# A change to a kernel

A Trainium2 kernel in raw Bass. Each change is traced through the code before it is run; then its result is given, and at the end why.

## The inputs

From the reference program:

~~~python
D_MODEL = 1024
BATCH = 1
SEQ = 256
DEPTH = 2
D_FF = 2816
HEAD_DIM_A = 64
N_HEADS_A = 8
N_KV_HEADS_A = 2
GROUP_A = N_HEADS_A // N_KV_HEADS_A
WINDOW = 128
BLOCK = 128
N_HEADS_B = 8
Q_LORA_RANK = 256
KV_LORA_RANK = 128
QK_NOPE_DIM = 64
QK_ROPE_DIM = 32
QK_DIM_B = QK_NOPE_DIM + QK_ROPE_DIM
V_DIM_B = 64
ROPE_BASE = 10000.0
WIDTH_A = N_HEADS_A * HEAD_DIM_A
WIDTH_B = N_HEADS_B * V_DIM_B
IN_SPLITS = (WIDTH_A, N_KV_HEADS_A * HEAD_DIM_A, N_KV_HEADS_A * HEAD_DIM_A,
             Q_LORA_RANK, KV_LORA_RANK, QK_ROPE_DIM, D_MODEL, D_MODEL)
IN_WIDTH = sum(IN_SPLITS)
IN_OFFSETS = tuple(int(o) for o in np.cumsum(IN_SPLITS)[:-1])
EPS = 1e-6
NEG = -1e30
kernel_name = "hybrid_swa_sink_mla_gated_macaron"
_drawn_inputs = setup_inputs
def setup_inputs(seed: int = 0) -> dict:
    key = jax.random.key(seed)
    ks = iter(jax.random.split(key, 32))
    L = DEPTH
    def w(shape, fan_in):
        return jax.random.normal(next(ks), shape, jnp.float32) * fan_in ** -0.5
    def gain(shape):
        return 1.0 + 0.02 * jax.random.normal(next(ks), shape, jnp.float32)
    x = jax.random.normal(next(ks), (BATCH, SEQ, D_MODEL), jnp.float32)
    start = jax.random.randint(next(ks), (BATCH, 1), 0, 4096, dtype=jnp.int32)
    positions = start + jnp.arange(SEQ, dtype=jnp.int32)[None, :]
    return {
        "x": x,
        "positions": positions,
        "ffn1_norm": gain((L, D_MODEL)),
        "ffn1_w_gate": w((L, D_MODEL, D_FF), D_MODEL),
        "ffn1_w_up": w((L, D_MODEL, D_FF), D_MODEL),
        "ffn1_w_down": w((L, D_FF, D_MODEL), D_FF),
        "mix_norm": gain((L, D_MODEL)),
        "w_in": w((L, D_MODEL, IN_WIDTH), D_MODEL),
        "swa_q_norm": gain((L, HEAD_DIM_A)),
        "swa_k_norm": gain((L, HEAD_DIM_A)),
        "swa_sinks": 0.5 * jax.random.normal(next(ks), (L, N_HEADS_A), jnp.float32),
        "mla_q_lora_norm": gain((L, Q_LORA_RANK)),
        "mla_w_uq": w((L, Q_LORA_RANK, N_HEADS_B * QK_DIM_B), Q_LORA_RANK),
        "mla_kv_lora_norm": gain((L, KV_LORA_RANK)),
        "mla_w_ukv": w((L, KV_LORA_RANK, N_HEADS_B * (QK_NOPE_DIM + V_DIM_B)), KV_LORA_RANK),
        "mla_q_norm": gain((L, QK_DIM_B)),
        "mla_k_norm": gain((L, QK_DIM_B)),
        "w_branch_a": w((L, WIDTH_A, D_MODEL), WIDTH_A),
        "w_branch_b": w((L, WIDTH_B, D_MODEL), WIDTH_B),
        "w_out": w((L, D_MODEL, D_MODEL), D_MODEL),
        "ffn2_norm": gain((L, D_MODEL)),
        "ffn2_w_gate": w((L, D_MODEL, D_FF), D_MODEL),
        "ffn2_w_up": w((L, D_MODEL, D_FF), D_MODEL),
        "ffn2_w_down": w((L, D_FF, D_MODEL), D_FF),
    }
def setup_inputs(seed=0):
    import zlib
    import numpy as np
    out = dict(_drawn_inputs(seed))
    spreads = {}
    factors = {'ffn1_norm': 4.458,
     'mix_norm': 6.258,
     'swa_q_norm': 8.0,
     'swa_k_norm': 8.0,
     'swa_sinks': 22.968,
     'mla_q_lora_norm': 8.0,
     'mla_kv_lora_norm': 8.0,
     'mla_q_norm': 8.0,
     'mla_k_norm': 8.0,
     'ffn2_norm': 5.159}
    for name, (base, spread) in spreads.items():
        noise = np.random.default_rng([zlib.crc32(name.encode()), seed]).standard_normal(out[name].shape)
        drawn = base * np.exp(spread * noise) if base else spread * noise
        out[name] = __import__('jax').numpy.asarray(drawn.astype(out[name].dtype))
    for name, factor in factors.items():
        out[name] = (out[name] * factor).astype(out[name].dtype)
    return out
~~~

## The kernel

This version passes the check below. Parts that the changes do not touch are left out, as marked.

~~~python
from contextlib import ExitStack
import numpy as np
import concourse.bass as bass
from concourse import mybir
F32 = mybir.dt.float32
F32R = mybir.dt.float32r
I32 = mybir.dt.int32
ALU = mybir.AluOpType
ACT = mybir.ActivationFunctionType
AX = mybir.AxisListType.X
P = 128
D_MODEL, SEQ, DEPTH, D_FF = 1024, 256, 2, 2816
TT = SEQ // P
KC = D_MODEL // P
HALF = 512
HA, DA, GA = 8, 64, 4
HB, NOPE, ROPE, VB = 8, 64, 32, 64
QKB = NOPE + ROPE
QRANK, KVRANK = 256, 128
EPS = 1e-6
NEG = -1e30
SCALE_A = DA ** -0.5
SCALE_B = float(np.float32(QKB ** -0.5))
FB = D_FF // P
GU_COLS = 2 * KC * P
DN_COLS = D_MODEL
PROJ_COLS = 512 + 128 + 128 + QRANK + KVRANK + ROPE
Q0, K0, V0, CQ0, CKV0, KR0 = 0, 512, 640, 768, 1024, 1152
UQ_COLS = HB * QKB
UKV_COLS = HB * (NOPE + VB)
MIX = ([("gate", 0)] + [("proj", k) for k in range(KC)] + [("gate", j) for j in range(1, 4)]
# ... lines 32 to 35 left out
MIX_SLOTS = 3
MIX_COLS = {"proj": PROJ_COLS, "gate": GU_COLS, "uq": UQ_COLS, "ukv": UKV_COLS, "branch": GU_COLS, "out": GU_COLS}
MIX0 = FB
FFN2_0 = FB + len(MIX)
BLOCKS = 2 * FB + len(MIX)
def at_block(kind, j):
    return MIX0 + MIX.index((kind, j))
assert FB % 2 == 0 and len(MIX) % MIX_SLOTS == 0
GATE_BANK = (0, 2, 0, 2, 3, 2, 3, 2)
A_ORDER, A_BANK = (0, 4, 1, 5, 2, 6, 3, 7), (4, 5, 6, 7, 4, 5, 6, 7)
Q_BANK, K_BANK, K_ORDER = (4, 5, 6, 7), (0, 1, 3, 7), (3, 0, 1, 2)
X_BANK = (2, 3, 4, 6, 5, 7, 2, 3)
RS_BANK = (5, 2, 5)
PROJ_GROUPS = ((0, 384), (384, 768), (768, PROJ_COLS))
PROJ_BANK = ((4, 5, 1), (6, 7, 3))
RS_STEPS = 2
A_GAIN = [SCALE_A * 2.0 ** (8.0 * (h + 1) / HA) for h in range(HA)]
TWO_PI = 2 * np.pi
TWO_PI_PARTS = (6.28125, float(np.float32(TWO_PI - 6.28125) // 2 ** -20 * 2 ** -20), 0.0)
TWO_PI_PARTS = TWO_PI_PARTS[:2] + (float(np.float32(TWO_PI - TWO_PI_PARTS[0] - TWO_PI_PARTS[1])),)
HALF_PI = float(np.float32(np.pi / 2))
PI_IN = 3.1415925
ROUND = 1.5 * 2.0 ** 23
TAB_STEPS = 7 + 2 * 11
V_STEPS = 18
SEGS = 3
class Signal:
    def __init__(self, sem, per_layer, first=0):
        self.sem, self.per_layer, self.first = sem, per_layer, first
    def at(self, layer, k):
        return layer * self.per_layer + (k + 1 + self.first)
def build(nc, x_in, pos_in, cols_in, rows_in, w_ffn, w_proj, w_gate, w_uq, w_ukv, w_branch, w_out,
          masks_in, freq_in, out):
    with ExitStack() as ctx:
        def sb(name, shape, dt=F32):
            return ctx.enter_context(nc.sbuf_tensor(name, shape, dt))
        def signal(name, per_layer, first=0):
            return Signal(ctx.enter_context(nc.semaphore(name)), per_layer, first)
# ... lines 74 to 76 left out
        raw_gu, wh_gu, wl_gu = ([w[:, i * GU_COLS:(i + 1) * GU_COLS] for i in range(2)] for w in (w_raw, w_hi, w_lo))
# ... lines 78 to 94 left out
        kTA = sb("kTA", [P, SEQ])
        qkB_PT = sb("qkB_PT", [P, 2 * TT * HB * QKB])
        qB = qkB_PT[:, 0:TT * HB * QKB].rearrange("p (t n) -> p t n", t=TT)
        kB = qkB_PT[:, TT * HB * QKB:].rearrange("p (t n) -> p t n", t=TT)
        PT = qkB_PT[:, :].rearrange("p (h n) -> p h n", h=HB)
        qTB = sb("qTB", [QKB, HB, SEQ])
        kTB = sb("kTB", [QKB, HB, SEQ])
        S = sb("S", [P, HB, SEGS * P])
        folded = S[:, :, :].rearrange("p h n -> p (h n)")[:, 4 * HALF:6 * HALF].rearrange("p (b s n) -> p b s n", b=2, s=2)
        oTh = sb("oTh", [P, 8, SEQ], F32R)
        oTl = sb("oTl", [P, 8, SEQ], F32R)
        SG = sb("SG", [P, KC, 2 * SEQ])
        ident = sb("ident", [P, P])
        maskA = sb("maskA", [P, SEGS * P])
        maskB = sb("maskB", [P, SEGS * P])
        negdist = maskA
        posk_i = sb("posk_i", [P, SEQ], I32)
        posk = S[:, 0, 0:SEQ]
        posq_i = sb("posq_i", [P, TT], I32)
        posq = sb("posq", [P, TT])
        turn = sb("turn", [P, 2, TT * 16])
        trig = sb("trig", [P, 2, TT, 16])
        cols = sb("cols", [P, 7 + 3 * KC])
        rows = sb("rows", [P, 2 * ROPE + HA])
        cg = sb("cg", [P, 2, TT, ROPE])
# ... lines 120 to 141 left out
        ps = ctx.enter_context(nc.psum_tensor("ps", [P, 8, HALF], F32))
        raw_gu_in = [signal(f"raw_gu_in{i}", 16 * FB) for i in range(2)]
# ... lines 144 to 148 left out
        lo_gu = signal("lo_gu", BLOCKS, 2)
# ... lines 150 to 165 left out
        g_low = signal("g_low", 2 * FB)
        u_low = signal("u_low", 2 * FB)
        gate_sum = signal("gate_sum", 2 * FB)
        up_sum = signal("up_sum", 2 * FB)
        silu_done = signal("silu_done", 2 * FB)
        prod_done = signal("prod_done", 2 * FB)
        a_hi = signal("a_hi", 2 * FB)
        a_lo = signal("a_lo", 2 * FB)
        acc_done = signal("acc_done", 3 * 3)
        small_in = signal("small_in", 16)
        rows_in_done = signal("rows_in_done", 16)
        x_in_done = [signal(f"x_in_done{h}", 0) for h in range(2)]
        start_in = [signal(f"start_in{i}", 0) for i in range(4)]
        start_hi = signal("start_hi", 0)
        start_lo = signal("start_lo", 0)
        third_hi = signal("third_hi", 0)
        ident_in = signal("ident_in", 0)
        table_in = signal("table_in", 0)
        tab = signal("tab", 0)
        trig_done = signal("trig_done", 1)
        half_set = signal("half_set", 0)
        silu_ready = signal("silu_ready", 0)
        out_done = signal("out_done", 0)
        proj_act = signal("proj_act", 6)
        tanh_done = signal("tanh_done", KC)
# ... lines 191 to 227 left out
        def pt_copied(l, br, h):
            sig = (pt_act, pt_dve)[(br + h // 4) % 2]
            return sig.sem, sig.at(l, br * 4 + h % 4)
# ... lines 231 to 239 left out
        def start_cols(i):
            c = (i % 2) * KC * P + (i // 2) * HALF
            return slice(c, c + HALF)
        block = ctx.enter_context(nc.Block())
        @block.sync
        def _(sp):
            sp.dma_start(ident[:, :], masks_in[0, :, 0:P]).then_inc(ident_in.sem, 16)
            x_tokens = x_in.rearrange("b (t p) d -> p (b t) d", p=P)
            def load_x(h):
                part = slice(h * HALF, (h + 1) * HALF)
                sp.dma_start(x[:, :, part], x_tokens[:, :, part]).then_inc(x_in_done[h].sem, 16)
            def load_piece(i):
                sem = start_in[i].sem if i < 3 else raw_gu_in[0].sem
                sp.dma_start(raw_gu[0][:, start_cols(i)], w_ffn[0, :, start_cols(i)]).then_inc(sem, 16)
            load_x(0)
            load_piece(0)
            load_x(1)
            load_piece(1)
            load_piece(2)
            load_piece(3)
            for s, sem in enumerate((start_in[3].sem, raw_gu_in[1].sem)):
                part = slice(s * KC * P, (s + 1) * KC * P)
                sp.dma_start(raw_gu[1][:, part], w_ffn[1, :, part]).then_inc(sem, 16)
            def load_mix(l, k):
                kind, j = MIX[k]
# ... lines 265 to 267 left out
                if k < 2:
                    sp.wait_ge(lo_gu.sem, lo_gu.at(l, FB - 2 + k))
                elif k == 2:
                    sp.wait_ge(lo_d.sem, lo_d.at(l, FB - 1))
                else:
                    sp.wait_ge(lo_gu.sem, lo_gu.at(l, MIX0 + k - MIX_SLOTS))
                sp.dma_start(mix_raw[k % MIX_SLOTS][:, 0:MIX_COLS[kind]], src[l * count + j])\
                  .then_inc(mix_in[k % MIX_SLOTS].sem, 16)
            def load_small(l):
                sp.dma_start(cols[:, :], cols_in[l]).then_inc(small_in.sem, 16)
                sp.dma_start(rows[:, :], rows_in[l:l + 1, :].to_broadcast([P, 2 * ROPE + HA])).then_inc(rows_in_done.sem, 16)
            def load_gu(row, b):
                sp.dma_start(raw_gu[b], w_ffn[row, :, 0:GU_COLS]).then_inc(raw_gu_in[b].sem, 16)
            def load_d(row, b):
                sp.dma_start(raw_d[b], w_ffn[row, :, GU_COLS:]).then_inc(raw_d_in[b].sem, 16)
            def load_ffn_first(l, w):
                for b in range(2):
                    if w == 1:
                        sp.wait_ge(lo_gu.sem, lo_gu.at(l, MIX0 + OUT + 1 + b))
                    elif l > 0:
                        sp.wait_ge(lo_gu.sem, lo_gu.at(l - 1, FFN2_0 + FB - 2 + b))
                    if l + w > 0:
                        load_gu((2 * l + w) * FB + b, b)
                if l == 0 and w == 0:
                    load_d(0, 0)
                    sp.wait_ge(lo_gu.sem, lo_gu.at(0, 0))
                    load_gu(2, 0)
                    load_d(1, 1)
                    return
                for b in range(2):
                    if w == 1:
                        sp.wait_ge(lo_gu.sem, lo_gu.at(l, MIX0 + OUT + 3))
                    else:
                        sp.wait_ge(lo_d.sem, lo_d.at(l - 1, 2 * FB - 2 + b))
                    load_d((2 * l + w) * FB + b, b)
            def load_ffn_rest(l, w):
                o0 = (0, FFN2_0)[w]
                first = 0
                if l == 0 and w == 0:
                    first = 1
                    sp.wait_ge(lo_gu.sem, lo_gu.at(0, 1))
                    load_gu(3, 1)
                    sp.wait_ge(lo_d.sem, lo_d.at(0, 0))
# ... lines 311 to 313 left out
                with sp.Fori(first, FB // 2 - 1) as i:
                    for b in range(2):
                        row = sp.snap(i * 2 + ((2 * l + w) * FB + b + 2))
                        sp.wait_ge(lo_gu.sem, i * 2 + lo_gu.at(l, o0 + b))
                        load_gu(row, b)
                        sp.wait_ge(lo_d.sem, i * 2 + lo_d.at(l, w * FB + b))
# ... lines 320 to 329 left out
                    load_small(l + 1)
            for i in range(2 * TT):
                t, half = i % 2, slice(i // 2 * HALF, (i // 2 + 1) * HALF)
                sp.wait_ge(x_done.sem, x_done.at(DEPTH - 1, 4 * TT + i))
                sp.dma_start(out[0, t * P:(t + 1) * P, half], x[:, t, half]).then_inc(out_done.sem, 16)
            sp.wait_ge(out_done.sem, 16 * 2 * TT)
            sp.wait_ge(small_in.sem, small_in.per_layer * DEPTH)
            sp.wait_ge(rows_in_done.sem, rows_in_done.per_layer * DEPTH)
        @block.gpsimd
        def _(pool):
            for s in (gu_used, d_used, lo_gu, lo_d):
                pool.sem_inc(s.sem, s.first)
            pool.memset(minus_half[:, :], -0.5).then_inc(half_set.sem, 1)
            pool.wait_ge(half_set.sem, 1)
            for h in range(2):
                pool.wait_ge(x_in_done[h].sem, 16)
                pool.sem_inc(x_done.sem, TT)
            step = [0]
            def then(ins):
                step[0] += 1
                ins.then_inc(tab.sem, 1)
                pool.wait_ge(tab.sem, step[0])
            def inverse_rms(l, n):
                done = [0]
                def then_rs(ins):
                    ins.then_inc(rs_done.sem, 1)
                    pool.wait_ge(rs_done.sem, rs_done.at(l, n * RS_STEPS + done[0]))
                    done[0] += 1
                pool.wait_ge(ms_var.sem, ms_var.at(l, n))
                then_rs(pool.tensor_tensor(rs[:, :], rs_step[:, 1, :], minus_half[:, 0:TT], ALU.pow))
                then_rs(pool.tensor_scalar(half_rs[:, :], rs[:, :], 0.5, None, ALU.mult))
# ... lines 361 to 407 left out
        def _(act):
# ... lines 409 to 413 left out
            for l in range(DEPTH):
                def split_mix(k):
                    m, ncols = k % MIX_SLOTS, MIX_COLS[MIX[k][0]]
                    act.wait_ge(mix_in[m].sem, l * mix_in[m].per_layer + 16 * (k // MIX_SLOTS + 1))
                    if k < 2:
                        act.wait_ge(gu_used.sem, gu_used.at(l, MIX0 + k - 2))
                    elif k == 2:
                        act.wait_ge(d_used.sem, d_used.at(l, FB - 1))
                    else:
                        act.wait_ge(gu_used.sem, gu_used.at(l, MIX0 + k - MIX_SLOTS))
                    act.activation(mix_hi[m][:, 0:ncols], mix_raw[m][:, 0:ncols], ACT.Copy).then_inc(hi_gu.sem, 1)
                def split_gu(n, i2, e):
                    b = e % 2
                    act.wait_ge(raw_gu_in[b].sem, i2 * 8 + n * (8 * FB) + 16 * (e // 2 + 1))
                    if e >= 2:
                        act.wait_ge(gu_used.sem, i2 + gu_used.at(n // 2, (0, FFN2_0)[n % 2] + e - 2))
                    elif n % 2:
                        act.wait_ge(gu_used.sem, gu_used.at(n // 2, MIX0 + OUT + 1 + e))
                    elif n > 0:
                        act.wait_ge(gu_used.sem, gu_used.at(n // 2 - 1, FFN2_0 + FB - 2 + e))
                    act.activation(wh_gu[b], raw_gu[b], ACT.Copy).then_inc(hi_gu.sem, 1)
                def start_high(i):
                    act.wait_ge(start_in[i].sem if i < 3 else raw_gu_in[0].sem, 16)
                    act.activation(wh_gu[0][:, start_cols(i)], raw_gu[0][:, start_cols(i)], ACT.Copy)\
                       .then_inc(start_hi.sem if i < 3 else hi_gu.sem, 1)
                def third_high(half):
                    part = slice(half * KC * P, (half + 1) * KC * P)
                    act.wait_ge(raw_gu_in[0].sem, 16 * 2)
                    act.wait_ge(gu_used.sem, gu_used.at(0, 0))
                    act.activation(wh_gu[0][:, part], raw_gu[0][:, part], ACT.Copy)\
                       .then_inc((third_hi, hi_gu)[half].sem, 1)
                def split_d(n, i2, e):
                    b = e % 2
                    act.wait_ge(raw_d_in[b].sem, i2 * 8 + n * (8 * FB) + 16 * (e // 2 + 1))
                    if e == 0 and n % 2:
                        act.wait_ge(gu_used.sem, gu_used.at(n // 2, MIX0 + OUT + 3))
                    else:
                        act.wait_ge(d_used.sem, i2 + (n * FB + e + 1))
                    act.activation(wh_d[b], raw_d[b], ACT.Copy).then_inc(hi_d.sem, 1)
                def gate_low(n, i2, e):
                    b = e % 2
                    act.wait_ge(gate_ps.sem, i2 + (n * FB + e + 1))
                    act.activation(folded[:, b, 0, :], ps[:, 2 * b, SEQ:2 * SEQ], ACT.Copy).then_inc(g_low.sem, 1)
                def gate_silu(n, i2, e):
                    b = e % 2
                    act.wait_ge(z_done.sem, i2 + (n * FB + e + 1))
                    act.activation(silu[:, b, :], silu[:, b, :], ACT.Silu).then_inc(silu_done.sem, 1)
                def up_low(n, i2, e):
                    b = e % 2
                    act.wait_ge(gu_used.sem, i2 + gu_used.at(n // 2, (0, FFN2_0)[n % 2] + e))
                    act.activation(folded[:, b, 1, :], ps[:, 2 * b + 1, SEQ:2 * SEQ], ACT.Copy).then_inc(u_low.sem, 1)
                def prod_high(n, i2, e):
                    b = e % 2
                    act.wait_ge(prod_done.sem, i2 + (n * FB + e + 1))
                    act.activation(aTh[:, b, :], prod[:, b, :], ACT.Copy).then_inc(a_hi.sem, 1)
                def squares(n, h, tokens=range(TT)):
                    for t in tokens:
                        act.wait_ge(x_done.sem, x_done.at(l, 4 * n + h * TT + t - 2 * TT))
                        act.activation(SG[:, 2 * t + h, :], x[:, t, h * HALF:(h + 1) * HALF], ACT.Square,
                                       accum_out=ss[:, 2 * t + h:2 * t + h + 1]).then_inc(ss_done.sem, 1)
                def columns_high(n, part=range(KC)):
                    act.wait_ge(small_in.sem, small_in.per_layer * (l + 1))
                    for c in part:
                        act.wait_ge(ht_ps.sem, ht_ps.at(l, KC * n + c))
                        act.activation(hTh[:, c, :], ps[:, X_BANK[c], c // 6 * SEQ:(c // 6 + 1) * SEQ], ACT.Copy,
                                       scale=cols[:, 7 + n * KC + c:8 + n * KC + c]).then_inc(ht_hi.sem, 1)
                def norm(n):
                    squares(n, 0)
                    columns_high(n)
                    squares(n, 1, (0,))
                def load_table(func):
                    act.activation(scrap[:, 0:1], scrap[:, 1:2], func)
                def spread_rs(n):
                    act.wait_ge(rsb_ps.sem, rsb_ps.at(l, n))
                    act.activation(rsB[:, :], ps[:, RS_BANK[n], 0:SEQ], ACT.Copy).then_inc(rsb_done.sem, 1)
                def ffn(w, split_following):
                    n = 2 * l + w
                    split_d(n, 0, 0)
                    load_table(ACT.Silu)
                    spread_rs(2 * w)
                    gate_low(n, 0, 0)
                    up_low(n, 0, 0)
                    gate_silu(n, 0, 0)
                    if n == 0:
                        third_high(0)
                    prod_high(n, 0, 0)
                    if n == 0:
                        third_high(1)
                    gate_low(n, 0, 1)
                    if n > 0:
                        split_gu(n, 0, 2)
                    gate_silu(n, 0, 1)
                    split_d(n, 0, 1)
                    with act.Fori(0, FB // 2 - 2) as i:
                        for e in (2, 3):
                            up_low(n, i * 2, e - 1)
                            split_gu(n, i * 2, e + 1)
                            prod_high(n, i * 2, e - 1)
                            split_d(n, i * 2, e)
                            gate_low(n, i * 2, e)
# ... lines 514 to 528 left out
                if l == 0:
# ... lines 530 to 539 left out
                    for s, (landed, sig) in enumerate(((start_in[3], start_hi), (raw_gu_in[1], hi_gu))):
                        part = slice(s * KC * P, (s + 1) * KC * P)
                        act.wait_ge(landed.sem, 16)
                        act.activation(wh_gu[1][:, part], raw_gu[1][:, part], ACT.Copy).then_inc(sig.sem, 1)
                ffn(0, lambda: split_mix(0))
                split_mix(1)
# ... lines 546 to 561 left out
                def gate_tanh(j):
                    act.wait_ge(gz_done.sem, gz_done.at(l, j))
                    act.activation(SG[:, j, :], SG[:, j, :], ACT.Tanh, scale=0.5).then_inc(tanh_done.sem, 1)
                gate_tanh(0)
                split_mix(GATE1 + 2)
# ... lines 567 to 584 left out
                for c in range(GA):
                    act.activation(qTA[:, c, :], ps[:, 4 + c // 2, c % 2 * SEQ:(c % 2 + 1) * SEQ], ACT.Copy,
                                   scale=q_scale[:, c:c + 1]).then_inc(a_T.sem, 1)
                act.activation(kTA[:, :], ps[:, 6, 0:SEQ], ACT.Copy, scale=cols[:, 4:5]).then_inc(a_T.sem, 1)
                split_mix(UQ + 1)
                gate_tanh(3)
                split_mix(GATE4)
                act.wait_ge(gu_used.sem, gu_used.at(l, at_block("ukv", 0)))
                act.activation(vB[:, 0, :], ps[:, 3, :], ACT.Copy).then_inc(v_copied.sem, 1)
                act.activation(vB[:, 1, :], ps[:, 2, :], ACT.Copy).then_inc(v_copied.sem, 1)
                act.activation(sq[:, 0:2 * HALF].rearrange("p (b n) -> p b n", b=2), ps[:, 0:2, :], ACT.Square)\
                   .then_inc(k_sq.sem, 1)
                load_table(ACT.Exp)
                split_mix(GATE4 + 1)
                def exps(br, heads):
                    for h in heads:
                        act.wait_ge(top_done.sem, top_done.at(l, 2 * br + h // 4))
                        for t, (a, b) in enumerate(((0, P), (P, SEGS * P))):
                            ins = act.activation(S[:, h, a:b], S[:, h, a:b], ACT.Exp, bias=ntop[:, 2 * h + t:2 * h + t + 1],
                                                 scale=(SCALE_A, SCALE_B)[br], accum_out=den[:, 2 * h + t:2 * h + t + 1])
                        ins.then_inc(p_done.sem, 1)
# ... lines 606 to 611 left out
                def copy_pt(br):
                    for h in range(4 * br, 4 * br + 4):
                        act.wait_ge(pt_ps.sem, pt_ps.at(l, br * HB + h))
                        act.activation(PT[:, h, :], ps[:, 4 + h % 4, 0:SEGS * P], ACT.Copy).then_inc(pt_act.sem, 1)
                def o_high(br):
                    for c in range(2):
                        act.wait_ge(ot_ps.sem, ot_ps.at(l, 2 * br + c))
                        act.activation(oTh[:, 4 * br + 2 * c:4 * br + 2 * c + 2, :].rearrange("p c n -> p (c n)"),
                                       ps[:, c, :], ACT.Copy).then_inc(ot_hi.sem, 1)
                def exp_sinks(half):
                    cells = slice(half * HB, (half + 1) * HB)
                    act.activation(esink[:, cells], sinkx[:, cells], ACT.Exp).then_inc(sink_out.sem, 1)
# ... lines 624 to 630 left out
                for f in range(4):
                    act.wait_ge(b_ps.sem, b_ps.at(l, f))
                    act.activation(qTB[:, 2 * f:2 * f + 2, :].rearrange("p h n -> p (h n)"), ps[0:QKB, Q_BANK[f], :],
                                   ACT.Copy, scale=cols[0:QKB, 5:6]).then_inc(bq_T.sem, 1)
                gate_tanh(6)
                for i, f in enumerate(K_ORDER):
                    act.wait_ge(b_ps.sem, b_ps.at(l, 4 + i))
                    act.activation(kTB[:, 2 * f:2 * f + 2, :].rearrange("p h n -> p (h n)"), ps[0:QKB, K_BANK[f], :],
                                   ACT.Copy, scale=cols[0:QKB, 6:7]).then_inc(bk_T.sem, 1)
                copy_pt(0)
                split_mix(BRANCH + 1)
# ... lines 642 to 664 left out
        def _(dve):
            dve.wait_ge(ident_in.sem, 16)
            for l in range(DEPTH):
                def split_mix(k):
                    m, ncols = k % MIX_SLOTS, MIX_COLS[MIX[k][0]]
                    dve.wait_ge(hi_gu.sem, hi_gu.at(l, MIX0 + k))
                    dve.tensor_tensor(mix_lo[m][:, 0:ncols], mix_raw[m][:, 0:ncols], mix_hi[m][:, 0:ncols].bitcast(F32),
                                      ALU.subtract).then_inc(lo_gu.sem, 1)
                def split_gu(n, i2, e):
                    b = e % 2
                    dve.wait_ge(hi_gu.sem, i2 + hi_gu.at(n // 2, (0, FFN2_0)[n % 2] + e))
                    dve.tensor_tensor(wl_gu[b], raw_gu[b], wh_gu[b].bitcast(F32), ALU.subtract).then_inc(lo_gu.sem, 1)
                def split_second(n):
                    for half, sig in enumerate((lo_first, lo_gu)):
                        if n == 0 and half == 0:
                            dve.wait_ge(start_hi.sem, 4)
                        else:
                            dve.wait_ge(hi_gu.sem, hi_gu.at(n // 2, (0, FFN2_0)[n % 2] + 1))
                        part = slice(half * KC * P, (half + 1) * KC * P)
                        dve.tensor_tensor(wl_gu[1][:, part], raw_gu[1][:, part], wh_gu[1][:, part].bitcast(F32), ALU.subtract)\
                           .then_inc(sig.sem, 1)
                def third_low(half):
                    if half == 0:
                        dve.wait_ge(third_hi.sem, 1)
                    else:
                        dve.wait_ge(hi_gu.sem, hi_gu.at(0, 2))
                    part = slice(half * KC * P, (half + 1) * KC * P)
                    ins = dve.tensor_tensor(wl_gu[0][:, part], raw_gu[0][:, part], wh_gu[0][:, part].bitcast(F32), ALU.subtract)
                    if half == 1:
                        ins.then_inc(lo_gu.sem, 1)
                def start_low(i):
                    if i < 3:
                        dve.wait_ge(start_hi.sem, i + 1)
                    else:
                        dve.wait_ge(hi_gu.sem, hi_gu.at(0, 0))
                    dve.tensor_tensor(wl_gu[0][:, start_cols(i)], raw_gu[0][:, start_cols(i)],
                                      wh_gu[0][:, start_cols(i)].bitcast(F32), ALU.subtract)\
                       .then_inc(start_lo.sem if i < 3 else lo_gu.sem, 1)
                def last_square(n, h=1):
                    part = x[:, 1, h * HALF:(h + 1) * HALF]
                    dve.wait_ge(x_done.sem, x_done.at(l, 4 * n + h * TT + 1 - 2 * TT))
                    dve.scalar_tensor_tensor(out=sq[:, h * HALF:(h + 1) * HALF], in0=part, scalar=1.0, in1=part, op0=ALU.mult,
                                             op1=ALU.mult, accum_out=ss[:, 2 + h:3 + h]).then_inc(ss_done.sem, 1)
                def mean_square(n):
                    dve.wait_ge(ss_done.sem, ss_done.at(l, 4 * n + 2 * TT - 1))
                    halves = ss[:, :].rearrange("p (t h) -> p t h", h=2)
                    dve.tensor_tensor(rs_step[:, 0, :], halves[:, :, 0], halves[:, :, 1], ALU.add).then_inc(ms_sum.sem, 1)
                    dve.wait_ge(ms_sum.sem, ms_sum.at(l, n))
                    dve.tensor_scalar(rs_step[:, 1, :], rs_step[:, 0, :], 1.0 / D_MODEL, EPS, ALU.mult, ALU.add)\
                       .then_inc(ms_var.sem, 1)
                def split_d(n, i2, e):
                    b = e % 2
                    dve.wait_ge(hi_d.sem, i2 + (n * FB + e + 1))
                    dve.tensor_tensor(wl_d[b], raw_d[b], wh_d[b].bitcast(F32), ALU.subtract).then_inc(lo_d.sem, 1)
                def gate_z(n, i2, e):
                    b = e % 2
                    dve.wait_ge(g_low.sem, i2 + (n * FB + e + 1))
                    dve.tensor_tensor(folded[:, b, 0, :], ps[:, 2 * b, 0:SEQ], folded[:, b, 0, :], ALU.add)\
                       .then_inc(gate_sum.sem, 1)
                    dve.wait_ge(gate_sum.sem, i2 + (n * FB + e + 1))
                    dve.tensor_tensor(silu[:, b, :], folded[:, b, 0, :], rsB[:, :], ALU.mult).then_inc(z_done.sem, 1)
                def up_prod(n, i2, e):
                    b = e % 2
                    dve.wait_ge(u_low.sem, i2 + (n * FB + e + 1))
                    dve.tensor_tensor(folded[:, b, 1, :], ps[:, 2 * b + 1, 0:SEQ], folded[:, b, 1, :], ALU.add)\
                       .then_inc(up_sum.sem, 1)
                    dve.wait_ge(silu_done.sem, i2 + (n * FB + e + 1))
                    dve.wait_ge(up_sum.sem, i2 + (n * FB + e + 1))
                    dve.tensor_tensor(prod[:, b, :], silu[:, b, :], folded[:, b, 1, :], ALU.mult)\
                       .then_inc(prod_done.sem, 1)
                def prod_low(n, i2, e):
                    b = e % 2
                    dve.wait_ge(a_hi.sem, i2 + (n * FB + e + 1))
                    dve.tensor_tensor(aTl[:, b, :], prod[:, b, :], aTh[:, b, :].bitcast(F32), ALU.subtract)\
                       .then_inc(a_lo.sem, 1)
                def residual(n):
                    for h in range(2):
                        for t in range(TT):
# ... lines 743 to 751 left out
                            dve.scalar_tensor_tensor(out=part, in0=ps[:, 4 + 2 * t + h, :], scalar=factor, in1=part,
                                                     op0=ALU.mult, op1=ALU.add).then_inc(x_done.sem, 1)
                def columns_low(n, part=range(KC)):
                    dve.wait_ge(small_in.sem, small_in.per_layer * (l + 1))
                    for c in part:
                        dve.wait_ge(ht_hi.sem, ht_hi.at(l, KC * n + c))
                        dve.scalar_tensor_tensor(out=hTl[:, c, :], in0=ps[:, X_BANK[c], c // 6 * SEQ:(c // 6 + 1) * SEQ],
                                                 scalar=cols[:, 7 + n * KC + c:8 + n * KC + c],
                                                 in1=hTh[:, c, :].bitcast(F32), op0=ALU.mult, op1=ALU.subtract)\
                           .then_inc(ht_lo.sem, 1)
                def ffn(w, split_following):
                    n = 2 * l + w
                    split_second(n)
                    split_d(n, 0, 0)
                    dve.wait_ge(rsb_done.sem, rsb_done.at(l, 2 * w))
                    gate_z(n, 0, 0)
                    up_prod(n, 0, 0)
                    prod_low(n, 0, 0)
                    if n == 0:
                        third_low(0)
                        third_low(1)
                        gate_z(n, 0, 1)
                    else:
                        gate_z(n, 0, 1)
                        split_gu(n, 0, 2)
                    split_d(n, 0, 1)
                    with dve.Fori(0, FB // 2 - 2) as i:
                        for e in (2, 3):
                            up_prod(n, i * 2, e - 1)
                            split_gu(n, i * 2, e + 1)
                            prod_low(n, i * 2, e - 1)
                            split_d(n, i * 2, e)
                            gate_z(n, i * 2, e)
                    up_prod(n, 0, FB - 3)
                    split_gu(n, 0, FB - 1)
                    prod_low(n, 0, FB - 3)
# ... lines 788 to 812 left out
                def then(ins):
                    ins.then_inc(v.sem, 1)
                    dve.wait_ge(v.sem, v.at(l, chain[0]))
                    chain[0] += 1
                def gate_scale(j):
                    dve.wait_ge(gu_used.sem, gu_used.at(l, at_block("gate", j)))
                    dve.tensor_tensor(SG[:, j, :].rearrange("p (g n) -> p g n", g=2),
                                      ps[:, GATE_BANK[j], :].rearrange("p (g n) -> p g n", g=2),
                                      rsB[:, :].unsqueeze(1).to_broadcast([P, 2, SEQ]), ALU.mult).then_inc(gz_done.sem, 1)
# ... lines 822 to 871 left out
                def scores(br, heads):
                    for i in heads:
                        dve.wait_ge(s_ps.sem, s_ps.at(l, br * HB + i))
                        h, bank = (A_ORDER[i], A_BANK[i]) if br == 0 else (i, 4 + i % 4)
                        added, slope, floor = ((negdist, 1.0 / A_GAIN[h], sink8[:, h:h + 1]), (maskB, 1.0, NEG))[br]
                        for t, (a, b) in enumerate(((0, P), (P, SEGS * P))):
                            cell = 2 * h + t
                            ins = dve.tensor_tensor_reduce(S[:, h, a:b], ps[:, bank, a:b], added[:, a:b], slope, floor, ALU.add,
                                                           ALU.max, top[:, cell:cell + 1])
                        ins.then_inc(s_sb.sem, 1)
# ... lines 882 to 905 left out
                def tops(br, half):
                    g = HB // 2
                    heads, cells = slice(half * g, (half + 1) * g), slice(half * g * TT, (half + 1) * g * TT)
                    dve.wait_ge(s_sb.sem, s_sb.at(l, br * HB + (HB if br == 0 else heads.stop) - 1))
                    ins = dve.tensor_scalar(ntop[:, cells], top[:, cells], -(SCALE_A, SCALE_B)[br], None, ALU.mult)
                    if br == 0:
                        then(ins)
                        ins = dve.tensor_tensor(sinkx[:, cells].rearrange("p (h t) -> p h t", t=TT),
                                                ntop[:, cells].rearrange("p (h t) -> p h t", t=TT),
                                                rows[:, 2 * ROPE + heads.start:2 * ROPE + heads.stop].unsqueeze(2)
                                                .to_broadcast([P, g, TT]), ALU.add)
                    ins.then_inc(top_done.sem, 1)
# ... lines 918 to 959 left out
                def copy_pt(br):
                    for h in range(4 - 4 * br, HB - 4 * br):
                        dve.wait_ge(pt_ps.sem, pt_ps.at(l, br * HB + h))
                        dve.tensor_copy(PT[:, h, :], ps[:, 4 + h % 4, 0:SEGS * P]).then_inc(pt_dve.sem, 1)
                def o_low(br):
                    for c in range(2):
                        dve.wait_ge(ot_hi.sem, ot_hi.at(l, 2 * br + c))
                        part = slice(4 * br + 2 * c, 4 * br + 2 * c + 2)
                        dve.tensor_tensor(oTl[:, part, :].rearrange("p c n -> p (c n)"), ps[:, c, :],
                                          oTh[:, part, :].rearrange("p c n -> p (c n)").bitcast(F32),
                                          ALU.subtract).then_inc(ot_lo.sem, 1)
                def branch_ready(br, p):
                    if p % 2 == 0:
                        dve.wait_ge(br_ps.sem, br_ps.at(l, br * 2 + p // 2))
                    else:
                        dve.wait_ge(gu_used.sem, gu_used.at(l, MIX0 + BRANCH + br * 2 + p // 2))
                def gate_a(p):
                    branch_ready(0, p)
                    dve.wait_ge(tanh_done.sem, tanh_done.at(l, 2 * p + 1))
                    part = SG[:, 2 * p:2 * p + 2, 0:SEQ]
                    dve.scalar_tensor_tensor(out=part, in0=part, scalar=1.0, in1=ps[:, p, :].rearrange("p (c n) -> p c n", c=2),
                                             op0=ALU.add, op1=ALU.mult).then_inc(gated_a.sem, 1)
                def merge_b(p):
                    branch_ready(1, p)
                    m2 = merge[:, p % 2, :, :]
                    dve.scalar_tensor_tensor(out=m2, in0=SG[:, 2 * p:2 * p + 2, SEQ:], scalar=1.0,
                                             in1=ps[:, p, :].rearrange("p (c n) -> p c n", c=2),
                                             op0=ALU.add, op1=ALU.mult).then_inc(gated_b.sem, 1)
                    dve.wait_ge(gated_b.sem, gated_b.at(l, p))
                    dve.tensor_tensor(m2, m2, SG[:, 2 * p:2 * p + 2, 0:SEQ], ALU.add).then_inc(merged.sem, 1)
                    dve.wait_ge(m_hi.sem, m_hi.at(l, p))
                    dve.tensor_tensor(hTl[:, 2 * p:2 * p + 2, :], m2, hTh[:, 2 * p:2 * p + 2, :].bitcast(F32), ALU.subtract)\
                       .then_inc(m_lo.sem, 1)
# ... lines 993 to 1035 left out
        def _(pe):
            def mm(dst, w, m, start, stop):
                return pe.matmul(dst, w, m, start=start, stop=stop, skip_group_check=True)
            def weight_by_act(dst, wh, wl, mh, ml, start, stop):
                mm(dst, wh, mh, start, False)
                mm(dst, wh, ml, False, False)
                return mm(dst, wl, mh, False, stop)
            def act_by_weight(dst, ah, al, wh, wl, start, stop):
                mm(dst, ah, wh, start, False)
                mm(dst, ah, wl, False, False)
                return mm(dst, al, wh, False, stop)
            def keep_warm(n):
                for _ in range(n):
                    pe.matmul(ps[:, 1, 0:P], ident[:, :], ident[:, :], start=True, stop=True, skip_group_check=True)
            pe.wait_ge(ident_in.sem, 16)
            keep_warm(7)
            for l in range(DEPTH):
                def columns(n, halves=(0, 1)):
                    for h in halves:
                        pe.wait_ge(x_done.sem, x_done.at(l, 4 * n + (h + 1) * TT - 1 - 2 * TT))
                        for c in range(4 * h, 4 * h + 4):
                            if c >= 6:
                                pe.wait_ge(ht_lo.sem, ht_lo.at(l, KC * n + c - 6))
                            for t in range(TT):
                                ins = pe.transpose(ps[:, X_BANK[c], c // 6 * SEQ + t * P:c // 6 * SEQ + (t + 1) * P],
                                                   x[:, t, c * P:(c + 1) * P], ident[:, :])
                            ins.then_inc(ht_ps.sem, 1)
                def spread_rs(n):
                    pe.wait_ge(rs_done.sem, rs_done.at(l, n * RS_STEPS))
                    for t in range(TT):
                        ins = mm(ps[:, RS_BANK[n], t * P:(t + 1) * P], rs[:, t:t + 1].to_broadcast([P, P]), ident[:, :], True, True)
                    ins.then_inc(rsb_ps.sem, 1)
                def block_ready(o):
                    pe.wait_ge(lo_gu.sem, lo_gu.at(l, o))
                    return mix_hi[(o - MIX0) % MIX_SLOTS], mix_lo[(o - MIX0) % MIX_SLOTS]
                def two_halves(dst, hi, lo, n):
                    for k in range(KC):
                        pe.wait_ge(ht_lo.sem, ht_lo.at(l, KC * n + k))
                        for s in range(2):
                            c = (s * KC + k) * P
                            ins = weight_by_act(dst[:, s * SEQ:(s + 1) * SEQ], hi[:, c:c + P], lo[:, c:c + P],
                                                hTh[:, k, :], hTl[:, k, :], k == 0 and s == 0, k == KC - 1)
                    return ins
                def high(bank, hi, k, first):
                    mm(ps[:, bank, :], hi, hT[:, k, :, :].rearrange("p s n -> p (s n)"), first, False)
                def low(bank, lo, k, last):
                    return mm(ps[:, bank, 0:SEQ], lo, hTh[:, k, :], False, last)
                def gate_up(w, i2, e):
                    b = e % 2
                    pe.wait_ge(lo_gu.sem, i2 + lo_gu.at(l, (0, FFN2_0)[w] + e))
                    for s, sig in enumerate((gate_ps, gu_used)):
                        for k in range(KC):
                            c = (s * KC + k) * P
                            high(2 * b + s, wh_gu[b][:, c:c + P], k, k == 0)
                        for k in range(KC):
                            c = (s * KC + k) * P
                            ins = low(2 * b + s, wl_gu[b][:, c:c + P], k, k == KC - 1)
                        ins.then_inc(sig.sem, 1)
                def gate_up_first(w):
                    if l == 0 and w == 0:
                        return gate_up_start()
                    pe.wait_ge(lo_gu.sem, lo_gu.at(l, (0, FFN2_0)[w]))
                    for k in range(KC):
                        pe.wait_ge(ht_lo.sem, ht_lo.at(l, 2 * w * KC + k))
# ... lines 1100 to 1142 left out
                def down(w, i2, e, start=False, stop=False):
                    b = e % 2
                    pe.wait_ge(lo_d.sem, i2 + lo_d.at(l, w * FB + e))
                    pe.wait_ge(a_lo.sem, i2 + a_lo.at(l, w * FB + e))
                    for h in range(2):
                        for t in range(TT):
                            ins = act_by_weight(ps[:, 4 + 2 * t + h, :], aTh[:, b, t * P:(t + 1) * P],
                                                aTl[:, b, t * P:(t + 1) * P], wh_d[b][:, h * HALF:(h + 1) * HALF],
                                                wl_d[b][:, h * HALF:(h + 1) * HALF], start, stop)
                            if stop and h * TT + t < 3:
                                ins.then_inc(acc_done.sem, 1)
                    ins.then_inc(d_used.sem, 1)
# ... lines 1155 to 1227 left out
                def scores_b(heads):
                    for h in heads:
                        if h >= 4:
                            pe.wait_ge(s_sb.sem, s_sb.at(l, HB + h - 4))
                        else:
                            pe.wait_ge(*pt_copied(l, 0, h + 4))
                            if h == 0:
                                pe.wait_ge(bk_T.sem, bk_T.at(l, 3))
                        q, k = qTB[:, h, :], kTB[:, h, :]
                        mm(ps[:, 4 + h % 4, 0:P], q[:, 0:P], k[:, 0:P], True, True)
                        mm(ps[:, 4 + h % 4, P:SEGS * P], q[:, P:SEQ], k, True, True).then_inc(s_ps.sem, 1)
# ... lines 1239 to 1301 left out
                def transpose_group(src, bank, f):
                    for h in (2 * f, 2 * f + 1):
                        for t in range(TT):
                            ins = pe.transpose(ps[0:QKB, bank, (h % 2) * SEQ + t * P:(h % 2) * SEQ + (t + 1) * P],
                                               src[:, t, h * QKB:(h + 1) * QKB], ident[:, :])
                    ins.then_inc(b_ps.sem, 1)
                def transpose_q():
                    pe.wait_ge(q_rot.sem, q_rot.at(l, 0))
                    for f in range(4):
                        transpose_group(qB, Q_BANK[f], f)
                def transpose_k():
                    pe.wait_ge(k_norm.sem, k_norm.at(l, 0))
                    for f in K_ORDER:
                        if K_BANK[f] == 7:
                            pe.wait_ge(bq_T.sem, bq_T.at(l, 3))
                        elif K_BANK[f] == 3:
                            pe.wait_ge(gz_done.sem, gz_done.at(l, 6))
                        transpose_group(kB, K_BANK[f], f)
                def branches(br, p):
                    hi, lo = block_ready(MIX0 + BRANCH + 2 * br + p // 2)
                    groups = ((0, 1), (2, 3)) if p == 0 else ((0, 1, 2, 3),)
                    for g, chunks in enumerate(groups):
                        if p == 0:
                            pe.wait_ge(ot_lo.sem, ot_lo.at(l, 2 * br + g))
                        for j in range(2):
                            for c in chunks:
                                a = (((p % 2) * 2 + j) * 4 + c) * P
                                ins = weight_by_act(ps[:, p, j * SEQ:(j + 1) * SEQ], hi[:, a:a + P], lo[:, a:a + P],
                                                    oTh[:, 4 * br + c, :], oTl[:, 4 * br + c, :], c == 0 and j == 0, c == 3)
                    ins.then_inc((br_ps, gu_used)[p % 2].sem, 1)
# ... lines 1332 to 1364 left out
def kernel(**inputs):
# ... lines 1366 to 1369 left out
    def tiles(w, cols):
        n = w.shape[2] // cols
        return w.reshape(L, w.shape[1] // P, P, n, cols).transpose(0, 3, 2, 1, 4)
    def ffn_blocks(name):
        gate, up = (tiles(a[f"{name}_w_{part}"], P).reshape(L, FB, P, KC * P) for part in ("gate", "up"))
        down = a[f"{name}_w_down"].reshape(L, FB, P, D_MODEL)
        return np.concatenate([gate, up, down], axis=3)
# ... lines 1377 to 1394 left out
    arrays = {
# ... lines 1396 to 1411 left out
        "inv_freq": np.tile((10000.0 ** (-np.arange(16, dtype=f32) / f32(16))).astype(f32), (P, 1)),
# ... lines 1413 to 1415 left out
    args = [nc.dram_tensor(f"in_{k}", v.shape, mybir.dt.from_np(v.dtype), kind="ExternalInput").ap() for k, v in arrays.items()]
    args.append(nc.dram_tensor("out", (1, SEQ, D_MODEL), F32, kind="ExternalOutput").ap())
# ... lines 1418 to 1420 left out
~~~

## The check

Each version is built for the chip and then run in the instruction-level simulator with its race detector on. The run must end, and the outputs must be finite and agree with the reference within bounds. A version can fail by a data race, a semaphore race, a deadlock, NaN or inf, wrong values, a read of memory that it has not written, or a refusal by the build. The simulator fills memory that was never written with NaN and refuses most reads of bytes that still belong to an earlier tile.

## Change 1, to the kernel above

~~~diff
--- before.py
+++ after.py
@@ -104,6 +104,7 @@
         oTh = sb("oTh", [P, 8, SEQ], F32R)
         oTl = sb("oTl", [P, 8, SEQ], F32R)
         SG = sb("SG", [P, KC, 2 * SEQ])
+        third_raw = SG[:, KC // 2:, :].rearrange("p c n -> p (c n)")
         ident = sb("ident", [P, P])
         maskA = sb("maskA", [P, SEGS * P])
         maskB = sb("maskB", [P, SEGS * P])
@@ -175,7 +176,8 @@
         small_in = signal("small_in", 16)
         rows_in_done = signal("rows_in_done", 16)
         x_in_done = [signal(f"x_in_done{h}", 0) for h in range(2)]
-        start_in = [signal(f"start_in{i}", 0) for i in range(4)]
+        start_in = [signal(f"start_in{i}", 0) for i in range(5)]
+        third_in = signal("third_in", 0)
         start_hi = signal("start_hi", 0)
         start_lo = signal("start_lo", 0)
         third_hi = signal("third_hi", 0)
@@ -249,7 +251,7 @@
                 part = slice(h * HALF, (h + 1) * HALF)
                 sp.dma_start(x[:, :, part], x_tokens[:, :, part]).then_inc(x_in_done[h].sem, 16)
             def load_piece(i):
-                sem = start_in[i].sem if i < 3 else raw_gu_in[0].sem
+                sem = start_in[i if i < 3 else 4].sem
                 sp.dma_start(raw_gu[0][:, start_cols(i)], w_ffn[0, :, start_cols(i)]).then_inc(sem, 16)
             load_x(0)
             load_piece(0)
@@ -289,9 +291,8 @@
                     if l + w > 0:
                         load_gu((2 * l + w) * FB + b, b)
                 if l == 0 and w == 0:
+                    sp.dma_start(third_raw, w_ffn[2, :, 0:GU_COLS]).then_inc(third_in.sem, 16)
                     load_d(0, 0)
-                    sp.wait_ge(lo_gu.sem, lo_gu.at(0, 0))
-                    load_gu(2, 0)
                     load_d(1, 1)
                     return
                 for b in range(2):
@@ -339,6 +340,7 @@
         def _(pool):
             for s in (gu_used, d_used, lo_gu, lo_d):
                 pool.sem_inc(s.sem, s.first)
+            pool.sem_inc(raw_gu_in[0].sem, 16 * 2)
             pool.memset(minus_half[:, :], -0.5).then_inc(half_set.sem, 1)
             pool.wait_ge(half_set.sem, 1)
             for h in range(2):
@@ -433,14 +435,14 @@
                         act.wait_ge(gu_used.sem, gu_used.at(n // 2 - 1, FFN2_0 + FB - 2 + e))
                     act.activation(wh_gu[b], raw_gu[b], ACT.Copy).then_inc(hi_gu.sem, 1)
                 def start_high(i):
-                    act.wait_ge(start_in[i].sem if i < 3 else raw_gu_in[0].sem, 16)
+                    act.wait_ge(start_in[i if i < 3 else 4].sem, 16)
                     act.activation(wh_gu[0][:, start_cols(i)], raw_gu[0][:, start_cols(i)], ACT.Copy)\
                        .then_inc(start_hi.sem if i < 3 else hi_gu.sem, 1)
                 def third_high(half):
                     part = slice(half * KC * P, (half + 1) * KC * P)
-                    act.wait_ge(raw_gu_in[0].sem, 16 * 2)
+                    act.wait_ge(third_in.sem, 16)
                     act.wait_ge(gu_used.sem, gu_used.at(0, 0))
-                    act.activation(wh_gu[0][:, part], raw_gu[0][:, part], ACT.Copy)\
+                    act.activation(wh_gu[0][:, part], third_raw[:, part], ACT.Copy)\
                        .then_inc((third_hi, hi_gu)[half].sem, 1)
                 def split_d(n, i2, e):
                     b = e % 2
@@ -493,12 +495,12 @@
                     spread_rs(2 * w)
                     gate_low(n, 0, 0)
                     up_low(n, 0, 0)
+                    if n == 0:
+                        third_high(0)
                     gate_silu(n, 0, 0)
                     if n == 0:
-                        third_high(0)
+                        third_high(1)
                     prod_high(n, 0, 0)
-                    if n == 0:
-                        third_high(1)
                     gate_low(n, 0, 1)
                     if n > 0:
                         split_gu(n, 0, 2)
@@ -689,7 +691,7 @@
                     else:
                         dve.wait_ge(hi_gu.sem, hi_gu.at(0, 2))
                     part = slice(half * KC * P, (half + 1) * KC * P)
-                    ins = dve.tensor_tensor(wl_gu[0][:, part], raw_gu[0][:, part], wh_gu[0][:, part].bitcast(F32), ALU.subtract)
+                    ins = dve.tensor_tensor(wl_gu[0][:, part], third_raw[:, part], wh_gu[0][:, part].bitcast(F32), ALU.subtract)
                     if half == 1:
                         ins.then_inc(lo_gu.sem, 1)
                 def start_low(i):
@@ -766,13 +768,13 @@
                     dve.wait_ge(rsb_done.sem, rsb_done.at(l, 2 * w))
                     gate_z(n, 0, 0)
                     up_prod(n, 0, 0)
-                    prod_low(n, 0, 0)
                     if n == 0:
                         third_low(0)
+                    prod_low(n, 0, 0)
+                    gate_z(n, 0, 1)
+                    if n == 0:
                         third_low(1)
-                        gate_z(n, 0, 1)
                     else:
-                        gate_z(n, 0, 1)
                         split_gu(n, 0, 2)
                     split_d(n, 0, 1)
                     with dve.Fori(0, FB // 2 - 2) as i:
~~~

### Trace

1. The diff, in order.
   - `third_raw`: a new view of `SG[:, 4:8, :]`, flattened to 4*512 = 2048 columns.
   - `start_in` grows from 4 to 5 semaphores and `third_in` is new.
   - SP `load_piece(3)` signals `start_in[4]`, no longer `raw_gu_in[0]`.
   - SP `load_ffn_first(0, 0)`: row 2 goes into `third_raw` with no wait. The wait on `lo_gu.at(0, 0)` and `load_gu(2, 0)` go.
   - Pool adds 32 to `raw_gu_in[0]`.
   - ACT: `start_high(3)` waits `start_in[4]`. `third_high` waits `third_in` and reads `third_raw`. Its halves now stand around `gate_silu(0)`.
   - DVE: `third_low` reads `third_raw`. Its halves now stand after `up_prod(0)` and after `gate_z(1)`.

2. Shape and legality. `GU_COLS` = 2*8*128 = 2048, equal to the width of `third_raw`; each half is 1024 columns. `SG` is F32 by the default of `sb`, and channels 4 to 7 lie next to each other, so `(c n)` merges. The DMA source `w_ffn[2, :, 0:GU_COLS]` is [128, 2048]. Both DVE inputs are SBUF views that start at partition 0. No SBUF bytes are added.

3. Who else touches `SG[:, 4:8]` before the third block has been split? The printed `squares` writes `SG[:, 2 * t + h, :]` with t and h in 0..1, so channels 0 to 3. The next printed writer of channels 4 to 7 is `gate_scale(j)` in the mixer, on DVE. DVE ran `third_low(1)` far earlier in its queue, and that waited for `hi_gu.at(0, 2)`, ACT's last read of `third_raw`. ACT's reads are therefore ordered before the mixer's writes; DVE's own reads are ordered through `third_low(1)`'s `lo_gu` increment, PE's wait for it and the later `gu_used` that `gate_scale` waits for. Some scratch definitions are left out (lines 120 to 141) and are not guessed at. On the printed writers the landing area is free.

4. Does each reader wait for the landing? ACT has `act.wait_ge(third_in.sem, 16)`, and `third_in` has exactly one DMA increment of 16, so 16 means that all of it has landed. DVE half 0 waits `third_hi` >= 1, signalled by ACT after that wait. DVE half 1 waits `hi_gu.at(0, 2)`. Both DVE reads are behind the landing through ACT.

5. Counts on `raw_gu_in[0]`. `split_gu(0, i2, e)` waits `i2 * 8 + 16 * (e // 2 + 1)`. Block 2 is never split by it for n = 0; the first even block is 4, at i = 0, e = 3, with a wait of 48. Increments: Pool 32, row 4's DMA 16, total 48. Middle trip: block 6 at i = 1 waits 16 + 48 = 64, and 32 + 2*16 = 64. Last even block, 20: 176, and rows 4, 6, ..., 20 are 9 loads, 32 + 144 = 176. For n = 1 the first wait is 176 + 16 = 192, the next load. Every threshold equals the full sum.

6. Can a different set of increments meet the wait of 48? Without Pool's 32 it would take three DMAs. Row 6 is issued only after `lo_gu` of block 4, which follows the split that waits for 48. Only row 4 can be in flight, so both Pool and row 4 are needed. Is Pool's increment also ordered before row 4's DMA? Row 4 waits `2 + lo_gu.at(0, 0)` = 5, which needs `third_low(1)`. DVE reached it after `rsb_done`, fed by PE's wait on `rs_done`, which Pool signals after the `sem_inc` in its program. The order holds by that chain. The Trainium skill (DMA: Bandwidth & Descriptors) advises a dedicated DMA semaphore that is 0 at first DMA use. Here it reads 32 at row 4. That is a departure from the advice, yet the arithmetic asks for 48, so the skill's warning about partial engine completions filling a count does not bite: with 32 present, 48 still needs all 16 of row 4.

7. The block 0 pieces. `start_high(3)` waits `start_in[4]` >= 16, whose only increment is piece 3. Index 3 of `start_in` still belongs to the first half of block 1. `raw_gu_in[1]` still receives 16 from the start and 16 from row 3, unchanged.

8. The removed SP wait. It stood before `load_gu(2, 0)`, guarding `raw_gu[0]`, and before `load_d(1, 1)`. The first is gone. `load_d(1, 1)` is the first fill of `raw_d[1]`; of its printed readers, ACT's `split_d` waits `raw_d_in[1]`, and DVE's `split_d` waits `hi_d`, which ACT's `split_d` signals after that wait. The following `load_gu(3, 1)` has its own `lo_gu.at(0, 1)`, which is 4: Pool's 2 and DVE's blocks 0 and 1. That is reached after `split_second` has read `raw_gu[1]`. Row 4 into `raw_gu[0]` waits for 5, later than block 0's split. Nothing leaned on the removed line alone.

9. Overwriting `wh_gu[0]` and `wl_gu[0]`. `third_high` waits `gu_used.at(0, 0)`, signalled when PE has finished block 0; `up_low(0)` just before waits for the same value. DVE's read of `wh_gu[0]` in `start_low` precedes the `lo_gu` increment for block 0. `gate_up_start` is left out, but its block's completion signal is the one awaited. `third_low(0)` writes `wl_gu[0]` only after `third_hi`, hence after PE's reads.

10. Does the new order deadlock? ACT: `gate_low(0)`, `up_low(0)`, `third_high(0)`, `gate_silu(0)`, `third_high(1)`, `prod_high(0)`, `gate_low(1)`, `gate_silu(1)`, `split_d(1)`. DVE: `gate_z(0)`, `up_prod(0)`, `third_low(0)`, `prod_low(0)`, `gate_z(1)`, `third_low(1)`, `split_d(1)`.
    - `gate_silu(0)` needs `z_done` 1 from `gate_z(0)`, which needs only `g_low` and `rsb_done`.
    - `up_prod(0)` needs `silu_done` 1; ACT reaches it after `third_high(0)`, which needs only the DMA and PE.
    - `prod_low(0)` needs `a_hi` 1 from `prod_high(0)`, whose `prod_done` came from `up_prod(0)`.
    - `gate_z(1)` needs `g_low` 2, thus `gate_ps` 2. PE's block 1 needs `lo_gu` 4, already given by `split_second`, not the third block.
    - `third_low(1)` needs `hi_gu` of block 2, issued before `prod_high(0)`.
    - `gate_silu(1)` needs `gate_z(1)`, which is earlier on DVE; `split_d(1)` on DVE needs ACT's `split_d(1)`, which follows `gate_silu(1)`.
    Each wait points backward, so no cycle forms.

11. PSUM reuse under the moved halves. `gate_up` for block 2 writes banks 0 and 1 after waiting only `lo_gu` = 5. That increment comes from `third_low(1)`. On DVE, `gate_z(0)` and `up_prod(0)`, the readers of banks 0 and 1, stand before it in its strict FIFO. ACT's reads of them ended before `g_low` and `u_low`, which DVE waited for. Block 1's reads concern banks 2 and 3, guarded by `split_gu(3)` after `up_prod(1)`. So banks 0 and 1 are free when block 2 starts.

12. Order within `lo_gu` and `hi_gu`: `hi_gu` still counts block 0, block 1, `third_high(1)`, then `split_gu(3)`. `lo_gu` counts block 0, block 1, `third_low(1)`, then block 3. `split_gu(3)` is inside the loops, after both. Block indices stay aligned.

13. Weighing. No printed line gives a lost count, an unguarded overwrite or a cycle. The riskiest new access is the unwaited DMA into `SG[:, 4:8]`, closed by `SG[:, 2 * t + h, :]` staying in channels 0 to 3 and by `third_in`. The other exposure is Pool's 32 on a DMA semaphore, closed by the full sum of 48. The forecast is a pass, with some remaining risk in scratch views that are left out.

Verdict before the run: it passes the check (chance of passing: 82 in 100).

### Result

The version passed the check.

## Why change 1 passed

A near version failed with a semaphore race:

~~~text
SemaphoreRace: Activation (I-566) waits for semaphore $100 raw_gu_in0 >= 16, which can be met by SP (I-58) (incremented it to 16) and also by SP (I-61) (incremented it to 32): on hardware the wait may pass after either.
~~~

From that version to this one:

~~~diff
--- before.py
+++ after.py
@@ -177,5 +177,6 @@
         rows_in_done = signal("rows_in_done", 16)
         x_in_done = [signal(f"x_in_done{h}", 0) for h in range(2)]
-        start_in = [signal(f"start_in{i}", 0) for i in range(4)]
+        start_in = [signal(f"start_in{i}", 0) for i in range(5)]
+        third_in = signal("third_in", 0)
         start_hi = signal("start_hi", 0)
         start_lo = signal("start_lo", 0)
@@ -251,5 +252,5 @@
                 sp.dma_start(x[:, :, part], x_tokens[:, :, part]).then_inc(x_in_done[h].sem, 16)
             def load_piece(i):
-                sem = start_in[i].sem if i < 3 else raw_gu_in[0].sem
+                sem = start_in[i if i < 3 else 4].sem
                 sp.dma_start(raw_gu[0][:, start_cols(i)], w_ffn[0, :, start_cols(i)]).then_inc(sem, 16)
             load_x(0)
@@ -291,5 +292,5 @@
                         load_gu((2 * l + w) * FB + b, b)
                 if l == 0 and w == 0:
-                    sp.dma_start(third_raw, w_ffn[2, :, 0:GU_COLS]).then_inc(raw_gu_in[0].sem, 16)
+                    sp.dma_start(third_raw, w_ffn[2, :, 0:GU_COLS]).then_inc(third_in.sem, 16)
                     load_d(0, 0)
                     load_d(1, 1)
@@ -340,4 +341,5 @@
             for s in (gu_used, d_used, lo_gu, lo_d):
                 pool.sem_inc(s.sem, s.first)
+            pool.sem_inc(raw_gu_in[0].sem, 16 * 2)
             pool.memset(minus_half[:, :], -0.5).then_inc(half_set.sem, 1)
             pool.wait_ge(half_set.sem, 1)
@@ -434,10 +436,10 @@
                     act.activation(wh_gu[b], raw_gu[b], ACT.Copy).then_inc(hi_gu.sem, 1)
                 def start_high(i):
-                    act.wait_ge(start_in[i].sem if i < 3 else raw_gu_in[0].sem, 16)
+                    act.wait_ge(start_in[i if i < 3 else 4].sem, 16)
                     act.activation(wh_gu[0][:, start_cols(i)], raw_gu[0][:, start_cols(i)], ACT.Copy)\
                        .then_inc(start_hi.sem if i < 3 else hi_gu.sem, 1)
                 def third_high(half):
                     part = slice(half * KC * P, (half + 1) * KC * P)
-                    act.wait_ge(raw_gu_in[0].sem, 16 * 2)
+                    act.wait_ge(third_in.sem, 16)
                     act.wait_ge(gu_used.sem, gu_used.at(0, 0))
                     act.activation(wh_gu[0][:, part], third_raw[:, part], ACT.Copy)\
~~~

The easiest place to break was the landing of block 0's last piece. The change drops SP's `sp.wait_ge(lo_gu.sem, lo_gu.at(0, 0))`, so row 2's DMA can be in flight with piece 3. In the kernel before the change both used `raw_gu_in[0]`, but that wait needed `start_low(3)`, hence `start_high(3)`'s wait of 16, before row 2 was issued.

The near version kept both DMAs on `raw_gu_in[0]` without the wait. Its message says that Activation's wait for 16 can be met by SP (I-58) or by SP (I-61): likely piece 3 and row 2. Here `start_in[i if i < 3 else 4].sem` and `third_in.sem` each take one DMA increment of 16, so each wait has one source.

`pool.sem_inc(raw_gu_in[0].sem, 16 * 2)` replaces the two removed increments. Block 4 still waits for 48 = 32 + 16, and row 6 is not issued until block 4 has been split.

The rule comes from the message. The Trainium skill (DMA: Bandwidth & Descriptors) agrees: two DMAs in flight on one semaphore can fill its count before either has landed. On a chip the near version could split a piece that has not fully landed (not run).

The trace in hindsight. The forecast was right. Steps 4 and 7 decide it: `third_in` and `start_in[4]` each have a single incrementer. Steps 5 and 6 close the rest: recounted, 48, 64, 176 and 192 hold, and row 4 waits for `lo_gu` 5, behind Pool's 32. Step 8 treats the removed wait as a guard of `raw_gu[0]`; the near run shows that it also kept piece 3 and row 2 apart on one semaphore. Step 3 left scratch views among lines 120 to 141 open, and step 9 rested on the left-out `gate_up_start`; the pass settles both for the simulator, as well as step 6's doubt about the semaphore standing at 32 before row 4's DMA.

To carry over. When a change removes a wait between two DMAs so that both can be in flight, check that no wait on a completion semaphore they share counts only one of them, and recount every later threshold on the semaphore that lost increments.
